# A change to a kernel

A Trainium2 kernel in Tile. Each change is traced through the code before it is run; then its result is given, and at the end why.

## The inputs

From the reference program:

~~~python
D_MODEL = 1024
BATCH = 1
SEQ = 256
DEPTH = 1
GDN_HEADS = 8
GDN_DK = 128
GDN_DV = 128
GDN_CONV = 4
GDN_CHUNK = 64
MLA_HEADS = 8
MLA_Q_RANK = 384
MLA_KV_RANK = 256
MLA_NOPE = 128
MLA_ROPE = 64
MLA_V = 128
ROPE_THETA = 10000.0
Q_BLOCK = 128
D_FF = 2816
FFN_CONV = 3
EPS = 1e-6
SPLIT_SIZES = (
    3 * GDN_HEADS * GDN_DK if GDN_DK == GDN_DV else 2 * GDN_HEADS * GDN_DK + GDN_HEADS * GDN_DV,
    GDN_HEADS * GDN_DV,
    GDN_HEADS,
    GDN_HEADS,
    MLA_Q_RANK,
    MLA_KV_RANK,
    MLA_ROPE,
    D_MODEL,
    D_MODEL,
)
D_IN = sum(SPLIT_SIZES)
SSD_EXPAND = 2
SSD_D_INNER = SSD_EXPAND * D_MODEL
SSD_HEAD_DIM = 64
SSD_N_HEADS = SSD_D_INNER // SSD_HEAD_DIM
SSD_N_GROUPS = 4
SSD_D_STATE = 128
SSD_CONV = 4
SSD_CHUNK = 128
SSD_CONV_DIM = SSD_D_INNER + 2 * SSD_N_GROUPS * SSD_D_STATE
ATT_HEAD_DIM = 64
ATT_N_HEADS = D_MODEL // ATT_HEAD_DIM
ATT_N_KV = 4
ATT_WINDOW = 128
ATT_BLOCK = 128
ATT_SCALE = ATT_HEAD_DIM ** -0.5
ROPE_THETA_2 = 500000.0
def setup_inputs(seed=0):
    out = dict(first_inputs(seed))
    for name, value in second_inputs(seed + 1).items():
        if name != "x":
            out[name + "_2"] = value
    return out
def setup_inputs(seed=0):
    import zlib
    import numpy as np
    out = dict(_drawn_inputs(seed))
    spreads = {}
    factors = {'mla_q_norm_g': 5.277,
     'mla_kv_norm_g': 2.962,
     'conv_b_2': 3.19,
     'ssd_norm_g_2': 3.843,
     'q_norm_g_2': 7.802,
     'k_norm_g_2': 8.0,
     'sinks_2': 52.976,
     'norm2_g_2': 2.867,
     'b_router_group_2': 7.979,
     'b_router_expert_2': 5.308}
    for name, (base, spread) in spreads.items():
        noise = np.random.default_rng([zlib.crc32(name.encode()), seed]).standard_normal(out[name].shape)
        drawn = base * np.exp(spread * noise) if base else spread * noise
        out[name] = __import__('jax').numpy.asarray(drawn.astype(out[name].dtype))
    for name, factor in factors.items():
        out[name] = (out[name] * factor).astype(out[name].dtype)
    return out
~~~

## The kernel

This version passes the check below. Parts that the changes do not touch are left out, as marked.

~~~python
# ... lines 1 to 5 stand in the diff
from concourse import mybir
from concourse._compat import with_exitstack
F = mybir.dt.float32
R = mybir.dt.float32r
I32 = mybir.dt.int32
AF = mybir.ActivationFunctionType
OP = mybir.AluOpType
AX = mybir.AxisListType
PSUM = bass.MemoryType.PSUM
EPS = 1e-6
BIG = -float(2.0 ** 100)
MAGIC = float(0x5F3759DF)
def _consts():
    p = np.arange(128)
    f32 = np.float32
    parts = {}
    parts["ident"] = np.eye(128, dtype=f32)
    parts["tri"] = (p[:, None] <= p[None, :]).astype(f32)
    parts["stri"] = (p[:, None] < p[None, :]).astype(f32)
    parts["ones"] = np.ones((128, 128), f32)
    negt = np.where(p[:, None] > p[None, :], f32(BIG), f32(0)).astype(f32)
    parts["negt"] = negt
    parts["negc"] = negt.T
    parts["negp"] = np.where(p[None, :] <= p[:, None], f32(BIG), f32(0)).astype(f32)
    lev = []
    for s in (1, 2, 4, 8, 16, 32, 64):
        j, i = p[:, None], p[None, :]
        lev.append(((i // (2 * s) == j // (2 * s)) & (i % (2 * s) >= s) & (j % (2 * s) < s)).astype(f32))
    parts["lev"] = np.concatenate(lev, axis=1)
    perm = np.zeros((128, 128), f32)
    perm[(p // 64) * 64 + (p % 64 + 32) % 64, p] = 1.0
    parts["perm"] = perm
    inv = (10000.0 ** (-np.arange(32, dtype=f32) / f32(32))).astype(f32)
    ang = (np.arange(256, dtype=f32)[None, :] * inv[p % 32][:, None]).astype(f32)
    parts["cos"] = np.cos(ang).astype(f32)
    parts["sin"] = (np.sin(ang) * np.where(p % 64 < 32, -1.0, 1.0)[:, None]).astype(f32)
    invf = (500000.0 ** (-np.arange(0, 16, 2, dtype=f32) / f32(16))).astype(f32)
    parts["invf"] = np.tile(invf[None, :], (128, 1))
    parts["iota"] = np.tile(np.arange(32, dtype=f32)[None, :], (128, 1))
    fold = np.zeros((128, 64), f32)
    fold[p, (p // 64) * 32 + p % 32] = 1.0
    parts["fold"] = fold
    parts["iota64"] = np.tile(np.arange(64, dtype=f32)[None, :], (128, 1))
    parts["sel"] = ((p[:, None] % 32 == np.arange(32)[None, :]) & (p[:, None] < 64)).astype(f32)
    parts["desc"] = np.tile((8 - np.arange(8, dtype=f32))[None, :], (128, 1))
    return parts
_C = _consts()
_SETS = {
    "consts": ("ident", "tri", "stri", "ones", "invf", "iota", "fold", "iota64", "sel", "desc"),
    "consts1": ("lev", "perm", "cos", "sin"),
# ... lines 56 to 61 stand in the diff
        self.dbg = dbg or {}
        self.flip = 0
    def pools(self):
        tc, e = self.tc, self.ctx.enter_context
# ... lines 66 to 72 stand in the diff
        c, b = next((c, b) for c, b in ((32, 26), (128, 5), (256, 4)) if w <= c)
        return self.tp.tile([128, c], dt, name=name, tag=f"t{c}", bufs=b)[:, :w]
    def G(self, tag, bufs, name=None, dt=F):
        return self.ph.tile([128, 512], dt, name=name or tag, tag=tag, bufs=bufs)[:, :]
# ... lines 77 to 83 stand in the diff
        self.nc.sync.dma_start(t, self.a[key])
        at = 0
        for k in _SETS[key]:
            w = _C[k].shape[1]
            self.c[k] = t[:, at:at + w]
            at += w
    def dump(self, key, ap, sl=None):
        if key in self.dbg:
            d = self.dbg[key]
            self.nc.sync.dma_start(d if sl is None else sl(d), ap)
    def rsqrt(self, v, n, name="rs"):
        nc = self.nc
        y, t = self.T(n, name), self.T(n, name + "t")
        nc.vector.tensor_scalar(y.bitcast(I32), v.bitcast(I32), -0.5, MAGIC, op0=OP.mult, op1=OP.add)
        for _ in range(3):
            nc.vector.scalar_tensor_tensor(t, y, -0.5, y, op0=OP.mult, op1=OP.mult)
            nc.vector.tensor_tensor(t, t, v, op=OP.mult)
            nc.vector.scalar_tensor_tensor(y, t, 1.5, y, op0=OP.add, op1=OP.mult)
        return y
    def rstd(self, ssq, n, scale, eps=EPS, name="rs"):
        v = self.T(n, name + "v")
        self.nc.vector.tensor_scalar(v, ssq, scale, eps, op0=OP.mult, op1=OP.add)
        return self.rsqrt(v, n, name)
    def softplus(self, x, n):
# ... lines 108 to 110 left out
        nc.scalar.activation(e, m, AF.Exp, scale=-1.0)
        nc.vector.tensor_scalar(s, e, 2.0, None, op0=OP.add)
        nc.vector.reciprocal(s, s)
        nc.vector.tensor_tensor(s, s, e, op=OP.mult)
        nc.vector.tensor_tensor(s2, s, s, op=OP.mult)
        nc.vector.tensor_scalar(p, s2, 1.0 / 15, 1.0 / 13, op0=OP.mult, op1=OP.add)
        for d in (11, 9, 7, 5, 3, 1):
            nc.vector.tensor_tensor(p, p, s2, op=OP.mult)
            nc.vector.tensor_scalar(p, p, 1.0 / d, None, op0=OP.add)
# ... lines 120 to 126 stand in the diff
        raw = raw[:, :n].rearrange("p (a b) -> p a b", a=a)
        self.nc.sync.dma_start(raw, src)
        return raw
    def parts(self, w):
        nc = self.nc
        _, a, b = w.shape
        out = []
        for nm in ("whi", "wlo"):
            t = self.wp.tile([128, 1024], R, name=nm, tag=nm, bufs=self.NHL)
            out.append(t[:, :a * b].rearrange("p (a b) -> p a b", a=a))
        nc.scalar.activation(out[0], w, AF.Copy)
        nc.vector.tensor_tensor(out[1], w, out[0].bitcast(F), op=OP.subtract)
        return out
    def parts4(self, w):
        nc = self.nc
        _, a, b, c = w.shape
        out = []
        for nm in ("whi", "wlo"):
            t = self.wp.tile([128, 1024], R, name=nm, tag=nm, bufs=self.NHL)
            out.append(t[:, :a * b * c].rearrange("p (a b c) -> p a b c", a=a, b=b))
        nc.scalar.activation(out[0], w, AF.Copy)
        nc.vector.tensor_tensor(out[1], w, out[0].bitcast(F), op=OP.subtract)
        return [t.rearrange("p a b c -> p a (b c)") for t in out]
    def split(self, src, hi, lo, scale=None):
        nc = self.nc
        if scale is None:
            nc.scalar.activation(hi, src, AF.Copy)
            nc.vector.tensor_tensor(lo, src, hi.bitcast(F), op=OP.subtract)
        else:
            nc.scalar.activation(hi, src, AF.Copy, scale=scale)
            nc.vector.scalar_tensor_tensor(lo, src, scale, hi.bitcast(F), op0=OP.mult, op1=OP.subtract)
    def mm3(self, out, a, b, first, last):
        mm = self.nc.tensor.matmul
        mm(out, a[0], b[0], start=first, stop=False)
        mm(out, a[0], b[1], start=False, stop=False)
        mm(out, a[1], b[0], start=False, stop=last)
    def feat(self, out, w, x, m=128):
        nk = w[0].shape[1]
        for k in range(nk):
            self.mm3(out, (w[0][:, k, :], w[1][:, k, :]), (x[0][:, k, :], x[1][:, k, :]), k == 0, k == nk - 1)
    def feat2(self, w, x, name="mm"):
        p = self.bank(name)
        for j in range(2):
            self.feat(p[:, j * 256:j * 256 + 256], self.parts(w[:, :, j * 128:j * 128 + 128]), x)
        return p
    def setup(self):
# ... lines 173 to 175 left out
        with self.tc.tile_pool(name="c0", bufs=1) as c0:
# ... lines 177 to 183 left out
        def rows(name, items):
            t = self.T(128, name)
            at, off = 0, {}
# ... lines 187 to 190 left out
            pt = self.bank()
            nc.tensor.transpose(pt[:, :at], t[:at, :], self.c["ident"][:at, :at])
            o = self.cst.tile([128, 128], F, name=name + "T")
# ... lines 194 to 240 left out
    def norm_t(self, x, g, name):
        nc = self.nc
        rs = self.row_rstd(x, name)
        hi, lo = self.U8(name + "hi", R), self.U8(name + "lo", R)
# ... lines 245 to 276 left out
        nc.vector.scalar_tensor_tensor(out if out is not None else y, t, 1.0, y, op0=OP.add, op1=OP.mult)
    def gdn_scalars(self, h):
        nc, a = self.nc, self.a
        w = self.fetch(a["w_in"][0].rearrange("(k p) n -> p k n", p=128)[:, :, 4096:4112], 8, 16)
        p = self.bank("mm")
        self.feat(p[:16, :256], self.parts(w), h)
        ab = self.T(256, "ab")
        nc.vector.tensor_copy(ab[:16, :], p[:16, :256])
        pt = self.bank()
        for t in range(2):
            nc.tensor.transpose(pt[:, t * 16:t * 16 + 16], ab[:16, t * 128:t * 128 + 128], self.c["ident"][:16, :16])
        ptv = pt[:, :32].rearrange("p (t c) -> p t c", t=2)
        x = self.T(16, "dx").rearrange("p (t h) -> p t h", t=2)
        bias = self.b["gdn_dt_bias"][:, None, :].to_broadcast([128, 2, 8])
        nc.vector.tensor_tensor(x, ptv[:, :, 0:8], bias, op=OP.add)
        bt = self.gs.tile([128, 2, 8], F, name="beta")
        nc.scalar.activation(bt, ptv[:, :, 8:16], AF.Tanh, scale=0.5)
        nc.vector.tensor_scalar(bt, bt, 0.5, 0.5, op0=OP.mult, op1=OP.add)
        sp = self.softplus(x.rearrange("p t h -> p (t h)"), 16)
        ea = self.T(8, "ea")
        nc.scalar.activation(ea, self.b["gdn_a_log"], AF.Exp)
        gl = self.gs.tile([128, 2, 8], F, name="glog")
        nc.vector.scalar_tensor_tensor(gl, sp.rearrange("p (t h) -> p t h", t=2), -1.0,
                                       ea[:, None, :].to_broadcast([128, 2, 8]), op0=OP.mult, op1=OP.mult)
        pc = self.bank()
        glf = gl.rearrange("p t h -> p (t h)")
        nc.tensor.matmul(pc[:, 0:16], self.c["tri"], glf, start=True, stop=True)
        nc.tensor.matmul(pc[:, 16:32], self.c["ones"], glf, start=True, stop=True)
        gc = self.gs.tile([128, 2, 8], F, name="gcum")
        ng = self.gs.tile([128, 2, 8], F, name="ngcum")
        eg = self.gs.tile([128, 2, 8], F, name="eg")
        kd = self.gs.tile([128, 2, 8], F, name="kd")
        gcf = gc.rearrange("p t h -> p (t h)")
        nc.vector.tensor_copy(gcf, pc[:, 0:16])
        nc.vector.tensor_scalar(ng, gc, -1.0, None, op0=OP.mult)
        nc.scalar.activation(eg, gc, AF.Exp)
        nc.vector.tensor_tensor(kd.rearrange("p t h -> p (t h)"), pc[:, 16:32], gcf, op=OP.subtract)
        nc.scalar.activation(kd, kd, AF.Exp)
        self.gd = dict(beta=bt, glog=gl, ng=ng, eg=eg, kd=kd)
        self.dump("glog", gl)
        self.dump("beta", bt)
    def gdn_proj(self, h, g):
        nc = self.nc
        win = self.a["w_in"][0].rearrange("(k p) n -> p k n", p=128)
        out = []
        for i in range(4):
            p = self.feat2(self.fetch(win[:, :, i * 1024 + g * 256:i * 1024 + g * 256 + 256], 8, 256), h)
            y = self.G("pr", 8)
            if i < 3:
                n0 = i * 8 + g * 2
                self.conv2(p, y, [[self.v["qkvw"][:, k * 24 + n:k * 24 + n + 1] for k in (3, 2, 1, 0)]
                                  for n in (n0, n0 + 1)])
                self.silu_half(y, 512)
            else:
                t = self.T(512, "th")
                nc.scalar.activation(t, p, AF.Tanh, scale=0.5)
                nc.vector.scalar_tensor_tensor(y, t, 1.0, p, op0=OP.add, op1=OP.mult)
            out.append(y)
        return out
    def gdn_group(self, g, proj):
        nc, c, mm = self.nc, self.c, self.nc.tensor.matmul
        qT, kT, vT, gate = proj
# ... lines 339 to 356 left out
        rs = self.rstd(ssq, 8, 1.0, name="grs")
# ... lines 358 to 426 left out
        for hh in range(2):
# ... lines 428 to 433 left out
        for hh in range(2):
            w, s = ws[:, hh * 256:hh * 256 + 128], ws[:, hh * 256 + 128:hh * 256 + 256]
            u = 2 * hh + 1
            mm(wS[:, hh * 256:hh * 256 + 128], w, s, start=True, stop=True)
            mm(wS[:, hh * 256 + 128:hh * 256 + 256], qT[:, sl(u)], s, start=True, stop=True)
# ... lines 439 to 442 left out
        for hh in range(2):
            nc.scalar.activation(qs[:, hh * 128:hh * 128 + 128], wSv[:, hh, 1, :], AF.Copy,
                                 scale=col(gd["eg"], 2 * hh + 1))
        po = self.bank()
        for u in U:
            mm(po[:, sl(u)], aT[:, sl(u)], uu[:, sl(u)], start=True, stop=True)
        o = self.G("gd", self.NGD, "oo")
        ov = o.rearrange("p (h t d) -> p h t d", h=2, t=2)
        pov = po.rearrange("p (h t d) -> p h t d", h=2, t=2)
        nc.scalar.activation(ov[:, :, 0, :], pov[:, :, 0, :], AF.Copy)
        nc.vector.tensor_tensor(ov[:, :, 1, :], pov[:, :, 1, :], qs.rearrange("p (h d) -> p h d", h=2), op=OP.add)
        sq = self.T(4, "sq")
        nc.vector.tensor_scalar(sq, rs[:, 0:4], 128.0 ** -0.5, None, op0=OP.mult)
        oq = self.T(4, "oq")
        for u in U:
            nc.scalar.activation(junk[:, sl(u)], o[:, sl(u)], AF.Square, scale=sq[:, u:u + 1],
                                 accum_out=oq[:, u:u + 1])
        ro = self.rstd(oq, 4, 1.0 / 128, name="ors")
        nc.vector.tensor_tensor(ro, ro, sq, op=OP.mult)
        on = self.G("gd", self.NGD, "on")
        nc.vector.tensor_tensor(u3(on), u3(o), bc4(ro), op=OP.mult)
# ... lines 464 to 473 stand in the diff
        nc.vector.tensor_reduce(nm[:, 1:2], p[:, 128:384], axis=AX.X, op=OP.max)
        if sink is not None:
            nc.vector.tensor_scalar(nm, nm, scale, sink, op0=OP.mult, op1=OP.max)
# ... lines 477 to 483 stand in the diff
                             accum_out=sm[:, 1:2])
        if sink is not None:
            es = self.T(2, "es")
            nc.scalar.activation(es, nm, AF.Exp, bias=sink)
            nc.vector.tensor_tensor(sm, sm, es, op=OP.add)
# ... lines 489 to 499 stand in the diff
        win = self.a["w_in"][0].rearrange("(k p) n -> p k n", p=128)
        raw = []
        for i in range(3):
            cols = 256 if i < 2 else 192
            w = self.fetch(win[:, :, 4112 + i * 256:4112 + i * 256 + cols], 8, cols)
            y = self.T(512, "lat")
            if i < 2:
                nc.scalar.activation(y, self.feat2(w, h), AF.Copy)
            else:
                p = self.bank("mm")
                self.feat(p[:, 0:256], self.parts(w[:, :, 0:128]), h)
                self.feat(p[0:64, 256:512], self.parts(w[:, :, 128:192]), h)
                nc.scalar.activation(y[:, 0:256], p[:, 0:256], AF.Copy)
                kp = self.T(256, "kp")
                nc.vector.tensor_copy(kp[0:64, :], p[0:64, 256:512])
                nc.vector.tensor_copy(kp[64:128, :], p[0:64, 256:512])
                self.kpe = self.ml.tile([128, 256], F, name="kpe")
                self.rope1(kp, self.kpe)
            raw.append(y)
        at = lambda i: raw[i // 2][:, (i % 2) * 256:(i % 2) * 256 + 256]
        pn = self.bank()
        for i in range(5):
            sq = self.T(256, "lsq")
# ... lines 523 to 572 stand in the diff
            for k in range(2):
# ... lines 574 to 584 stand in the diff
            mm(ps[:, 0:128], qn[:, q0], kn[:, q0], start=True, stop=False)
            mm(ps[:, 0:128], qpe[r, 0:128], self.kpe[r, 0:128], start=False, stop=False)
            mm(ps[:, 0:128], self.identr, self.negcr, start=False, stop=True)
# ... lines 588 to 604 stand in the diff
        nc.scalar.activation(t, self.feat2(self.fetch(wbr[:, :, c0 + j * 256:c0 + j * 256 + 256], 8, 256), h),
                             AF.Tanh, scale=0.5)
        py = self.bank("mm")
        ws = [self.fetch(w[:, k0:k0 + 8, j * 256:j * 256 + 256], 8, 256) for k0 in range(0, nk, 8)]
        for i in range(2):
            for k0 in range(0, nk, 8):
                wt = self.parts(ws[k0 // 8][:, :, i * 128:i * 128 + 128])
                for k in range(8):
                    K = k0 + k
                    xk = x[0][K // 8][:, K % 8, :], x[1][K // 8][:, K % 8, :]
                    self.mm3(py[:, i * 256:i * 256 + 256], (wt[0][:, k, :], wt[1][:, k, :]), xk, K == 0, K == nk - 1)
        return t, py
    def merge_first(self, h, wbr, first):
        acc = self.U8("acc")
        for j in range(4):
            t, py = self.branch(h, wbr, *first, j)
            self.nc.vector.scalar_tensor_tensor(acc[:, 2 * j:2 * j + 2, :].rearrange("p a b -> p (a b)"), t, 1.0, py,
                                                op0=OP.add, op1=OP.mult)
        return acc
    def merge(self, x, h, wbr, acc, second, wout):
        nc = self.nc
        out = self.accum()
        late = None
        for j in range(4):
            if callable(second):
                t = second(j)
            else:
                t, py = self.branch(h, wbr, *second, j)
                nc.vector.scalar_tensor_tensor(t, t, 1.0, py, op0=OP.add, op1=OP.mult)
            nc.vector.tensor_tensor(t, t, acc[:, 2 * j:2 * j + 2, :].rearrange("p a b -> p (a b)"), op=OP.add)
            m = self.T(512, "mhi", R), self.T(512, "mlo", R)
            self.split(t, *m)
            if late:
                late()
            late = (lambda j, m: lambda: self.accum_mm(out, m, self.fetch(wout[:, 2 * j:2 * j + 2, :], 2, 1024),
                                                       j == 0, j == 3))(j, m)
# ... lines 641 to 647 stand in the diff
            for t in range(2):
                s = slice(k * 256 + t * 128, k * 256 + t * 128 + 128)
                for n in range(2):
                    c = slice(n * 512, n * 512 + 512)
                    self.mm3(out[2 * t + n], (m[0][:, s], m[1][:, s]), (wt[0][:, 0, c], wt[1][:, 0, c]),
                             first and k == 0, last and k == 1)
    def accum_add(self, x, out, scale):
        for i in range(4):
            xv = x[:, i // 2, (i % 2) * 512:(i % 2) * 512 + 512]
            self.nc.vector.scalar_tensor_tensor(xv, out[i], scale, xv, op0=OP.mult, op1=OP.add)
    def block1(self):
        tc, a = self.tc, self.a
# ... lines 660 to 695 stand in the diff
    def ffn(self, x, h):
        nc = self.nc
        w = self.a["w_up"][0].rearrange("(k p) n -> p k n", p=128)
        wd = self.a["w_down"][0].rearrange("(k p) n -> p k n", p=128)
        out = self.accum()
        late = None
        for j in range(11):
            ys = []
            for s in range(2):
                c0 = s * 2816 + j * 256
                p = self.feat2(self.fetch(w[:, :, c0:c0 + 256], 8, 256), h)
# ... lines 707 to 709 left out
                ys.append(y)
            self.silu_half(ys[0], 512)
            nc.gpsimd.tensor_tensor(ys[0], ys[0], ys[1], op=OP.mult)
            m = self.T(512, "mhi", R), self.T(512, "mlo", R)
            self.split(ys[0], *m)
            if late:
                late()
            late = (lambda j, m: lambda: self.accum_mm(out, m, self.fetch(wd[:, 2 * j:2 * j + 2, :], 2, 1024),
                                                       j == 0, j == 10))(j, m)
        late()
        self.accum_add(x, out, 1.0)
# ... lines 721 to 728 left out
    def final_norm(self, x):
        g = self.brow2("norm_final_g")
        rs = self.row_rstd(x, "nf")
# ... lines 732 to 737 left out
    def ssd_scalars(self, h):
# ... lines 739 to 744 left out
        pt = self.bank()
# ... lines 746 to 778 left out
    def ssd_group(self, h, g):
        nc, c, mm, sd = self.nc, self.c, self.nc.tensor.matmul, self.sd
# ... lines 781 to 783 left out
        for i in range(3):
            if i < 2:
                wt = self.fetch(w[:, :, 2048 + g * 512 + i * 256:2048 + g * 512 + i * 256 + 256], 8, 256)
                ns = (4 * g + 2 * i, 4 * g + 2 * i + 1)
            else:
                wt = self.wp.tile([128, 2048], F, name="raw", tag="raw", bufs=self.NRAW)
                wt = wt.rearrange("p (k n) -> p k n", k=8)
                for j in range(2):
                    c0 = 4096 + j * 512 + g * 128
# ... lines 793 to 829 left out
        cb = bc[:, 128:384]
# ... lines 831 to 841 left out
        yb = [self.bank(), self.bank()]
# ... lines 843 to 869 left out
        rs = self.rstd(ssq, 2, 1.0 / 2048, name="zrs")
        nc.vector.tensor_scalar(rs, rs, 0.5, None, op0=OP.mult)
# ... lines 872 to 891 left out
    def ssd_out(self, g, so, acc):
        nc = self.nc
        w = self.a["w_ssd_out_2"][0].rearrange("(k p) n -> p k n", p=128)
        for half in range(2):
            raw = self.fetch(w[:, 4 * g:4 * g + 4, half * 512:half * 512 + 512], 4, 512)
            for j in range(2):
                wt = self.parts(raw[:, :, j * 256:j * 256 + 256])
# ... lines 899 to 910 left out
    def tokmm(self, x, w, nk, n0, n, kstep, evac):
        banks = [self.bank("mm") for _ in range(2)]
        for k0 in range(0, nk, kstep):
            kk = min(kstep, nk - k0)
            raw = self.fetch(w[:, k0:k0 + kk, n0:n0 + n], kk, n)
            for k1 in range(0, kk, 2):
                wt = self.parts(raw[:, k1:k1 + 2, :])
# ... lines 918 to 954 left out
    def head_norm(self, p, nh, g, out, t):
# ... lines 956 to 962 left out
        rs = self.rstd(ssq, nh, 1.0 / 64, name="hrs")
# ... lines 964 to 975 left out
    def swa_kv(self, h):
        nc = self.nc
        self.vv = self.gs.tile([128, 2, 256], F, name="vv2")
# ... lines 979 to 996 left out
    def swa_q(self, h, n):
# ... lines 998 to 1005 left out
        for j in range(2):
# ... lines 1007 to 1013 left out
            out.append(o)
        return out
    def swa_pair(self, qT, hp):
        nc, mm = self.nc, self.nc.tensor.matmul
        g = hp // 2
        po = self.bank()
        for i in range(2):
            r = slice(i * 64, i * 64 + 64)
            ps = self.bank()
            mm(ps[:, 0:128], qT[r, 0:128], self.kT[r, g, 0:128], start=True, stop=False)
            mm(ps[:, 0:128], self.identr, self.negcr, start=False, stop=True)
            mm(ps[:, 128:384], qT[r, 128:256], self.kT[r, g, 0:256], start=True, stop=False)
            mm(ps[:, 128:256], self.identr, self.negpr, start=False, stop=False)
            mm(ps[:, 256:384], self.identr, self.negcr, start=False, stop=True)
            hd = 2 * hp + i
            eT = self.attend(ps, 64.0 ** -0.5, self.b["sinks_2"][:, hd:hd + 1])
            mm(po[0:64, i * 256:i * 256 + 256], self.vv[:, 0, g * 64:g * 64 + 64], eT[:, 0:256], start=True, stop=False)
            mm(po[0:64, i * 256 + 128:i * 256 + 256], self.vv[:, 1, g * 64:g * 64 + 64], eT[:, 256:384],
               start=False, stop=True)
        for i in range(2):
            r = slice(i * 64, i * 64 + 64)
            self.split(po[0:64, i * 256:i * 256 + 256], self.ao[0][r, hp, :], self.ao[1][r, hp, :])
        if "swa" in self.dbg:
            o = self.T(256, "dbw")
            for i in range(2):
                nc.vector.tensor_copy(o[i * 64:i * 64 + 64, :], po[0:64, i * 256:i * 256 + 256])
            self.dump("swa", o, lambda d: d[:, hp * 256:hp * 256 + 256])
    def block2(self, x):
# ... lines 1042 to 1049 stand in the diff
            self.gs = es.enter_context(tc.tile_pool(name="gs2", bufs=1))
            self.rope2()
            self.ssd_scalars(h)
            self.swa_kv(h)
            self.ao = self.U8("aohi", R), self.U8("aolo", R)
            ys = self.U8("yssd")
            late = None
            for g in range(4):
# ... lines 1058 to 1060 left out
                if late:
                    self.ssd_out(*late)
                late = (g, so, ys)
# ... lines 1064 to 1066 left out
            self.ssd_out(*late)
            acc = self.merge_first(h, self.win2(), (7712, wt("w_attn_out_2"), ([self.ao[0]], [self.ao[1]]), 8))
            def second(j):
                c0 = 6688 + j * 256
                t = self.T(512, "mt")
                nc.scalar.activation(t, self.feat2(self.fetch(self.win2()[:, :, c0:c0 + 256], 8, 256), h),
                                     AF.Tanh, scale=0.5)
# ... lines 1074 to 1076 left out
            self.merge(x, h, None, acc, second, wt("w_out_2"))
            self.dump("x4", x)
    def h2_parts(self, x):
        nc = self.nc
        g = self.brow2("norm2_g_2")
        rs = self.row_rstd(x, "n4")
        v = lambda t: t.rearrange("p (t a) b -> p t (a b)", t=2)
        hi, lo = v(self.U8("h2hi", R)), v(self.U8("h2lo", R))
# ... lines 1085 to 1117 left out
    def route(self, hT):
        nc, c, mm = self.nc, self.c, self.nc.tensor.matmul
# ... lines 1120 to 1163 left out
        A = self.T(128, "rA")
# ... lines 1165 to 1188 left out
        nc, mm = self.nc, self.nc.tensor.matmul
# ... lines 1190 to 1217 left out
        raw = self.ph.tile([128, 2048], F, name="raw2", tag="raw2", bufs=self.NRAW2)
        raw = raw.rearrange("p (a b) -> p a b", a=a)
        self.nc.sync.dma_start(raw, src)
        return raw
    def moe(self, x, h2):
        nc, a, c, mm = self.nc, self.a, self.c, self.nc.tensor.matmul
# ... lines 1224 to 1228 left out
        gathered, zs, py = {}, {}, {}
        ring = [0]
        def up(n):
            zz = self.T(512, "zz")
            for i in range(2):
                e = 2 * n + i
                pz = self.bank("mm")
                for k0 in range(0, 8, 4):
                    if k0 == 0:
                        raw = self.wp.tile([128, 2048], F, name="raw", tag="raw", bufs=self.NRAW)
                    else:
                        raw = self.ph.tile([128, 2048], F, name="raw2", tag="raw2", bufs=self.NRAW2)
                    raw = raw.rearrange("p (k s n) -> p k s n", k=4, s=2)
                    nc.sync.dma_start(raw[:, :, 0, :], wg[e][:, k0:k0 + 4, :])
                    nc.sync.dma_start(raw[:, :, 1, :], wu[e][:, k0:k0 + 4, :])
                    rv = raw.rearrange("p k s n -> p k (s n)")
                    for k1 in range(0, 4, 2):
                        wt = self.parts(rv[:, k1:k1 + 2, :])
# ... lines 1247 to 1253 left out
        def down(n):
# ... lines 1255 to 1266 left out
            for i in range(2):
                j = 2 * pr + i
                hi, lo = pads[:, j, 0], pads[:, j, 1]
                o = slice(j * 32, j * 32 + 32)
                self.split(hv[:, :, i * 32:i * 32 + 32], hi[:, :, o], lo[:, :, o])
                raw = (self.fetch if i else self.fetch2)(wd[2 * n + i], 2, 1024)
                for k in range(2):
                    wt = self.parts(raw[:, k:k + 1, :])
# ... lines 1275 to 1305 left out
    def overflow(self, x, h2):
        nc, a, c, mm = self.nc, self.a, self.c, self.nc.tensor.matmul
# ... lines 1308 to 1315 left out
        with tc.For_i(0, n) as _:
            nc.vector.tensor_scalar(base, base, 32.0, None, op0=OP.add)
            nc.vector.memset(ecnt, 0.0)
            with tc.For_i(0, 64) as e:
                raw = [self.wp.tile([128, 2048], F, name="raw", tag="raw", bufs=self.NRAW) for _ in range(3)]
# ... lines 1321 to 1350 left out
                for s in range(2):
                    for k in range(8):
                        mm(pz[:32, s * 256:s * 256 + 256], xT[:, k * 32:k * 32 + 32],
                           raw[s][:, k * 256:k * 256 + 256], start=k == 0, stop=k == 7)
                th = self.T(256, "xth")
                nc.scalar.activation(th[:32, :], pz[:32, 0:256], AF.Tanh, scale=0.5)
# ... lines 1357 to 1363 left out
                ps = self.bank()
                for t in range(2):
                    nc.tensor.transpose(ps[:32, t * 128:t * 128 + 128], SW[:, t * 32:t * 32 + 32], c["ident"])
                SWT = self.T(256, "xST")
                nc.vector.tensor_copy(SWT[:32, :], ps[:32, :256])
                for m in range(2):
                    py = self.bank()
                    for k in range(2):
                        mm(py[:32, :], hT[:, k * 32:k * 32 + 32],
                           raw[2][:, k * 1024 + m * 512:k * 1024 + m * 512 + 512], start=k == 0, stop=k == 1)
                    y = self.T(512, "xy")
                    nc.vector.tensor_copy(y[:32, :], py[:32, :])
                    for t in range(2):
                        po = self.bank()
                        mm(po, SWT[:32, t * 128:t * 128 + 128], y[:32, :], start=True, stop=True)
                        xv = x[:, t, m * 512:m * 512 + 512]
                        nc.vector.tensor_tensor(xv, xv, po, op=OP.add)
    def block3(self, x):
# ... lines 1382 to 1389 stand in the diff
            self.moe(x, h2)
            self.overflow(x, h2)
            self.nc.sync.dma_start(self.a["out"][0].rearrange("(t p) d -> p t d", p=128), x)
_NAMES = (
    "x", "norm_mix_g", "w_in", "conv_qkv_w", "gdn_a_log", "gdn_dt_bias", "gdn_norm_g", "mla_q_norm_g", "w_uq",
    "mla_kv_norm_g", "w_ukv", "w_o_gdn", "w_o_mla", "w_out", "norm_ffn_g", "w_up", "conv_ffn_w", "w_down",
# ... lines 1396 to 1401 left out
def tile_two_blocks(ctx: ExitStack, tc: tile.TileContext, aps):
# ... lines 1403 to 1408 left out
def kernel(**inputs):
    import concourse.bacc as bacc
    from concourse.bass_utils import run_bass_kernel_spmd
# ... lines 1412 to 1421 left out
~~~

## The check

Each version is built for the chip and then run in the instruction-level simulator with its race detector on. The run must end, and the outputs must be finite and agree with the reference within bounds. A version can fail by a data race, a semaphore race, a deadlock, NaN or inf, wrong values, a read of memory that it has not written, or a refusal by the build. The simulator fills memory that was never written with NaN and refuses most reads of bytes that still belong to an earlier tile. Tile gives a tile its slot at its first write; tiles of one tag take their slots in the order in which the code first writes them, while other ready work may be reordered; a deadlock over slots is found when the kernel is built.

## Change 1, to the kernel above

~~~diff
--- before.py
+++ after.py
@@ -1,5 +1,5 @@
 import math
-from contextlib import ExitStack
+from contextlib import ExitStack, contextmanager
 import numpy as np
 import concourse.bass as bass
 import concourse.tile as tile
@@ -56,6 +56,9 @@
     "consts0": ("negt", "negc", "negp"),
 }
 _CARR = {s: np.ascontiguousarray(np.concatenate([_C[k] for k in ks], axis=1)) for s, ks in _SETS.items()}
+PLAN1 = "G0 P1 L0 M0 A0 M1 A1 P2 ob0 G1 M2 A2 ob1 M3 A3 oa0 P3 G2 ob2 gb0 gb1 gb2 gb3 ob3 oa1 G3 cb0 ga0 ga1 ga2 ga3 oa2 oa3"
+def pair(t, j):
+    return t[:, 2 * j:2 * j + 2, :].rearrange("p a b -> p (a b)")
 class Kern:
     def __init__(self, ctx, tc, aps, dbg=None):
         self.ctx, self.tc, self.nc, self.a = ctx, tc, tc.nc, aps
@@ -66,7 +69,21 @@
         self.cst = e(tc.tile_pool(name="cst", bufs=1))
         self.tp = e(tc.tile_pool(name="tp", bufs=1))
         self.wp = e(tc.tile_pool(name="wp", bufs=1))
-        self.ps = e(tc.tile_pool(name="ps", bufs=1, space=PSUM))
+    def phase(self, es, name, n512, banks):
+        e, tc = es.enter_context, self.tc
+        self.ph = e(tc.tile_pool(name=name, bufs=1))
+        self.ps = e(tc.tile_pool(name=name + "ps", bufs=1, space=PSUM))
+        self.n512, self.banks = n512, banks
+    def streams(self, *names):
+        at = self.tc.cur_priority
+        self.rank = {n: at + 20000 * i for i, n in enumerate(names)}
+        self.tc.cur_priority = at + 20000 * len(names)
+    @contextmanager
+    def on(self, name):
+        tc = self.tc
+        keep, tc.cur_priority = tc.cur_priority, self.rank[name]
+        yield
+        self.rank[name], tc.cur_priority = tc.cur_priority, keep
     def T(self, w, name, dt=F):
         if w > 256:
             return self.ph.tile([128, 512], dt, name=name, tag="t512", bufs=self.n512)[:, :w]
@@ -77,7 +94,7 @@
     def U8(self, name, dt=F):
         return self.tp.tile([128, 8, 256], dt, name=name, tag="u8", bufs=7)
     def bank(self, name="sm"):
-        return self.ps.tile([128, 512], F, name=name, tag=name, bufs={"mm": 3, "sm": 5}[name])
+        return self.ps.tile([128, 512], F, name=name, tag=name, bufs=self.banks[name])
     def consts(self, key, pool):
         n = _CARR[key].shape[1]
         t = pool.tile([128, n], F, name=key)
@@ -120,7 +137,7 @@
         nc.vector.scalar_tensor_tensor(p, p, 2.0, s, op0=OP.mult, op1=OP.mult)
         nc.vector.scalar_tensor_tensor(p, x, 0.0, p, op0=OP.max, op1=OP.add)
         return p
-    NRAW, NHL = 5, 3
+    NRAW, NHL = 4, 3
     def fetch(self, src, a, b):
         n = a * b
         raw = self.wp.tile([128, 2048], F, name="raw", tag="raw", bufs=self.NRAW)
@@ -464,10 +481,11 @@
         pt = turned(on)
         of = self.G("gd", self.NGD, "of")
         nc.vector.scalar_tensor_tensor(of, pt, self.v["gdn"], gate, op0=OP.mult, op1=OP.mult)
-        f = lambda t: t[:, 2 * g:2 * g + 2, :].rearrange("p h t -> p (h t)")
-        self.split(of, f(self.oa[0]), f(self.oa[1]))
+        out = self.T(512, "ofhi", R), self.T(512, "oflo", R)
+        self.split(of, *out)
         self.dump("o_a", of, lambda d: d[:, g * 512:g * 512 + 512])
-    def attend(self, p, scale, sink=None):
+        return out
+    def attend(self, p, scale, sink=None, bank="sm"):
         nc = self.nc
         nm = self.T(2, "nm")
         nc.vector.tensor_reduce(nm[:, 0:1], p[:, 0:128], axis=AX.X, op=OP.max)
@@ -477,7 +495,7 @@
             nc.vector.tensor_scalar(nm, nm, -1.0, None, op0=OP.mult)
         else:
             nc.vector.tensor_scalar(nm, nm, -scale, None, op0=OP.mult)
-        e = self.T(512, "pe")
+        e = self.ph.tile([128, 384], F, name="pe", tag="pe", bufs=3)
         sm = self.T(2, "sm")
         nc.scalar.activation(e[:, 0:128], p[:, 0:128], AF.Exp, scale=scale, bias=nm[:, 0:1], accum_out=sm[:, 0:1])
         nc.scalar.activation(e[:, 128:384], p[:, 128:384], AF.Exp, scale=scale, bias=nm[:, 1:2],
@@ -489,11 +507,11 @@
         nc.vector.reciprocal(sm, sm)
         nc.vector.tensor_scalar(e[:, 0:128], e[:, 0:128], sm[:, 0:1], None, op0=OP.mult)
         nc.vector.tensor_scalar(e[:, 128:384], e[:, 128:384], sm[:, 1:2], None, op0=OP.mult)
-        pt = self.bank()
+        pt = self.bank(bank)
         for i in range(3):
             nc.tensor.transpose(pt[:, i * 128:i * 128 + 128], e[:, i * 128:i * 128 + 128], self.c["ident"])
-        eT = self.T(512, "pT")
-        nc.scalar.activation(eT[:, :384], pt[:, :384], AF.Copy)
+        eT = self.ph.tile([128, 384], F, name="pT", tag="pe", bufs=3)
+        nc.scalar.activation(eT, pt[:, :384], AF.Copy)
         return eT
     def mla_latent(self, h):
         nc, c = self.nc, self.c
@@ -523,50 +541,53 @@
             nc.scalar.activation(sq, at(i), AF.Square)
             o = pn[:, 0:256] if i < 3 else pn[:, 256:512]
             nc.tensor.matmul(o, c["ones"], sq, start=i in (0, 3), stop=i in (2, 4))
-        v = self.T(512, "lv")
-        nc.vector.tensor_scalar(v[:, 0:256], pn[:, 0:256], 1.0 / 384, EPS, op0=OP.mult, op1=OP.add)
-        nc.vector.tensor_scalar(v[:, 256:512], pn[:, 256:512], 1.0 / 256, EPS, op0=OP.mult, op1=OP.add)
-        rs = self.rsqrt(v, 512, "lrs")
-        hi = self.ml.tile([128, 5, 256], R, name="lathi")
-        lo = self.ml.tile([128, 5, 256], R, name="latlo")
+        rs = []
+        for i, n in enumerate((384, 256)):
+            v = self.T(256, "lv")
+            nc.vector.tensor_scalar(v, pn[:, i * 256:i * 256 + 256], 1.0 / n, EPS, op0=OP.mult, op1=OP.add)
+            rs.append(self.rsqrt(v, 256, "lrs"))
+        a8 = self.U8("lata", R)
+        b2 = self.ml.tile([128, 2, 256], R, name="latb")
+        hi = [a8[:, i, :] for i in range(5)]
+        lo = [a8[:, 5 + i, :] for i in range(3)] + [b2[:, i, :] for i in range(2)]
         for i in range(5):
             g = self.v["gq"][:, i:i + 1] if i < 3 else self.v["gkv"][:, i - 3:i - 2]
-            r = rs[:, 0:256] if i < 3 else rs[:, 256:512]
+            r = rs[0 if i < 3 else 1]
             nc.vector.scalar_tensor_tensor(at(i), at(i), g, r, op0=OP.mult, op1=OP.mult)
-            self.split(at(i), hi[:, i, :], lo[:, i, :])
-        self.lat = (hi, lo)
-    def rope1(self, x, out):
-        nc = self.nc
-        p = self.bank()
+            self.split(at(i), hi[i], lo[i])
+        self.latq = a8[:, 0:3, :], a8[:, 5:8, :]
+        self.latkv = a8[:, 3:5, :], b2
+    def rope1(self, x, out, bank="sm"):
+        nc = self.nc
+        p = self.bank(bank)
         nc.tensor.matmul(p[:, :256], self.c["perm"], x, start=True, stop=True)
         t = self.T(256, "rp")
         nc.vector.tensor_tensor(t, p[:, :256], self.c["sin"], op=OP.mult)
         nc.vector.tensor_tensor(out, x, self.c["cos"], op=OP.mult)
         nc.vector.tensor_tensor(out, out, t, op=OP.add)
-    def mla_pair(self, g, wkv):
-        nc, mm = self.nc, self.nc.tensor.matmul
-        hi, lo = self.lat
+    def mla_proj(self, g):
+        nc = self.nc
+        xq, xkv = self.latq, self.latkv
+        tile = lambda n, w: self.ph.tile([128, 512], F, name=n, tag="aq", bufs=self.NAQ)[:, :w]
         wuq = self.a["w_uq"][0].rearrange("(k p) n -> p k n", p=128)
         rv = self.fetch(wuq[:, :, g * 384:g * 384 + 384], 3, 384).rearrange("p k (h c) -> p k h c", h=2)
-        xq = (hi[:, 0:3, :], lo[:, 0:3, :])
-        xkv = (hi[:, 3:5, :], lo[:, 3:5, :])
         p = self.bank("mm")
         for j in range(2):
             self.feat(p[:, j * 256:j * 256 + 256], self.parts(rv[:, :, j, 0:128]), xq)
-        qn = self.T(512, "qn")
+        qn = tile("qn", 512)
         nc.scalar.activation(qn, p, AF.Copy)
         p = self.bank("mm")
-        wpe = self.parts4(rv[:, :, :, 128:192])
-        self.feat(p[:, 0:256], wpe, xq)
+        self.feat(p[:, 0:256], self.parts4(rv[:, :, :, 128:192]), xq)
         qp = self.T(256, "qp")
         nc.scalar.activation(qp, p[:, 0:256], AF.Copy)
         qpe = self.T(256, "qpe")
-        self.rope1(qp, qpe)
-        wkv = self.parts(wkv)
+        self.rope1(qp, qpe, "mm")
+        w = self.a["w_ukv"][0].rearrange("(k p) n -> p k n", p=128)
+        wkv = self.parts(self.fetch(w[:, :, g * 512:g * 512 + 512], 2, 512))
         p = self.bank("mm")
         for j in range(2):
             self.feat(p[:, j * 256:j * 256 + 256], [x[:, :, j * 256:j * 256 + 128] for x in wkv], xkv)
-        kn = self.T(512, "kn")
+        kn = tile("kn", 512)
         nc.scalar.activation(kn, p, AF.Copy)
         p = self.bank("mm")
         for t in range(2):
@@ -574,11 +595,14 @@
                 wv = [x[:, k, :].rearrange("p (h s c) -> p h s c", h=2, s=2)[:, :, 1, :] for x in wkv]
                 xs = [x[:, k, t * 128:t * 128 + 128] for x in xkv]
                 self.mm3(p[:, t * 256:t * 256 + 256], xs, wv, k == 0, k == 1)
-        vv = self.T(512, "vv")
+        vv = tile("vv", 512)
         nc.scalar.activation(vv, p, AF.Copy)
-        po = self.bank()
+        return qn, qpe, kn, vv
+    def mla_attn(self, g, qn, qpe, kn, vv):
+        nc, mm = self.nc, self.nc.tensor.matmul
+        out = [self.ph.tile([128, 512], R, name=n, tag="ob", bufs=2) for n in ("obhi", "oblo")]
         for hh in range(2):
-            ps = self.bank()
+            ps = self.bank("at")
             q0, q1 = slice(hh * 256, hh * 256 + 128), slice(hh * 256 + 128, hh * 256 + 256)
             ka = slice(hh * 256, hh * 256 + 256)
             r = slice(hh * 64, hh * 64 + 64)
@@ -588,17 +612,53 @@
             mm(ps[:, 128:384], qn[:, q1], kn[:, ka], start=True, stop=False)
             mm(ps[:, 128:384], qpe[r, 128:256], self.kpe[r, 0:256], start=False, stop=False)
             mm(ps[:, 256:384], self.identr, self.negcr, start=False, stop=True)
-            eT = self.attend(ps, 192.0 ** -0.5)
-            o = po[:, hh * 256:hh * 256 + 256]
-            mm(o, vv[:, hh * 128:hh * 128 + 128], eT[:, 0:256], start=True, stop=False)
-            mm(po[:, hh * 256 + 128:hh * 256 + 256], vv[:, 256 + hh * 128:256 + hh * 128 + 128], eT[:, 256:384],
-               start=False, stop=True)
-        f = lambda t: t[:, 2 * g:2 * g + 2, :].rearrange("p h t -> p (h t)")
-        self.split(po, f(self.ob[0]), f(self.ob[1]))
-        if "o_b" in self.dbg:
-            o = self.T(512, "dbo")
-            nc.vector.tensor_copy(o, po)
-            self.dump("o_b", o, lambda d: d[:, g * 512:g * 512 + 512])
+            eT = self.attend(ps, 192.0 ** -0.5, bank="at")
+            po = self.bank("at")
+            mm(po[:, 0:256], vv[:, hh * 128:hh * 128 + 128], eT[:, 0:256], start=True, stop=False)
+            mm(po[:, 128:256], vv[:, 256 + hh * 128:256 + hh * 128 + 128], eT[:, 256:384], start=False, stop=True)
+            self.split(po[:, 0:256], out[0][:, ka], out[1][:, ka])
+            if "o_b" in self.dbg:
+                o = self.T(256, "dbo")
+                nc.vector.tensor_copy(o, po[:, 0:256])
+                self.dump("o_b", o, lambda d: d[:, g * 512 + hh * 256:g * 512 + hh * 256 + 256])
+        return out
+    def gate(self, h, wbr, c0, dst, js=range(4)):
+        for j in js:
+            p = self.feat2(self.fetch(wbr[:, :, c0 + j * 256:c0 + j * 256 + 256], 8, 256), h)
+            self.nc.scalar.activation(pair(dst, j), p, AF.Tanh, scale=0.5)
+    def out_part(self, w, g, o, acc):
+        raw = self.fetch(w[:, 2 * g:2 * g + 2, :], 2, 1024)
+        for j in range(4):
+            if j % 2 == 0:
+                wt = self.parts(raw[:, :, j * 256:j * 256 + 512])
+            p = self.bank("mm")
+            for i in range(2):
+                c = slice((j % 2) * 256 + i * 128, (j % 2) * 256 + i * 128 + 128)
+                for k in range(2):
+                    s = slice(k * 256, k * 256 + 256)
+                    self.mm3(p[:, i * 256:i * 256 + 256], (wt[0][:, k, c], wt[1][:, k, c]), (o[0][:, s], o[1][:, s]),
+                             k == 0, k == 1)
+            if g == 0:
+                self.nc.scalar.activation(pair(acc, j), p, AF.Copy)
+            else:
+                self.nc.vector.tensor_tensor(pair(acc, j), pair(acc, j), p, op=OP.add)
+    def gated(self, t, y, j, add=None):
+        nc = self.nc
+        nc.vector.scalar_tensor_tensor(pair(y, j), pair(t, j), 1.0, pair(y, j), op0=OP.add, op1=OP.mult)
+        if add is not None:
+            nc.vector.tensor_tensor(pair(y, j), pair(y, j), pair(add, j), op=OP.add)
+    def mix_out(self, x, y, w):
+        out = self.accum()
+        late = None
+        for j in range(4):
+            m = self.T(512, "mhi", R), self.T(512, "mlo", R)
+            self.split(y(j), *m)
+            if late:
+                late()
+            late = (lambda j, m: lambda: self.accum_mm(out, m, self.fetch(w[:, 2 * j:2 * j + 2, :], 2, 1024),
+                                                       j == 0, j == 3))(j, m)
+        late()
+        self.accum_add(x, out, 0.5)
     def branch(self, h, wbr, c0, w, x, nk, j):
         nc = self.nc
         t = self.T(512, "mt")
@@ -641,7 +701,7 @@
         late()
         self.accum_add(x, out, 0.5)
     def accum(self):
-        return [self.bank() for _ in range(4)]
+        return [self.bank(n) for n in (("at", "at", "sm", "sm") if "at" in self.banks else ("sm",) * 4)]
     def accum_mm(self, out, m, w, first, last):
         for k in range(2):
             wt = self.parts(w[:, k:k + 1, :])
@@ -660,36 +720,62 @@
         wt = lambda n: a[n][0].rearrange("(k p) n -> p k n", p=128)
         with ExitStack() as es:
             e = es.enter_context
-            self.ph = e(tc.tile_pool(name="ph1", bufs=1))
-            self.n512, self.NGD = 7, 9
+            self.phase(es, "ph1", 5, {"mm": 3, "sm": 3, "at": 2})
+            self.NGD, self.NAQ = 9, 5
             x = self.load_x4()
             self.setup()
             self.gs = e(tc.tile_pool(name="gs", bufs=1))
             self.ml = e(tc.tile_pool(name="ml", bufs=1))
             self.consts("consts1", self.ml)
             h = self.norm_t(x, self.v["g1"], "n1")
-            self.oa = self.U8("oahi", R), self.U8("oalo", R)
-            self.gdn_scalars(h)
-            proj = self.gdn_proj(h, 0)
-            self.mla_latent(h)
-            self.ob = self.U8("obhi", R), self.U8("oblo", R)
-            for g in range(4):
-                self.gdn_group(g, proj)
-                if g < 3:
-                    proj = self.gdn_proj(h, g + 1)
-                if g % 2 == 0:
-                    wkv2 = self.fetch(wt("w_ukv")[:, :, g * 512:g * 512 + 1024], 2, 1024)
-                self.mla_pair(g, wkv2[:, :, (g % 2) * 512:(g % 2) * 512 + 512])
-            one = lambda p: ([p[0]], [p[1]])
-            acc = self.merge_first(h, wt("w_in"), (5840, wt("w_o_mla"), one(self.ob), 8))
+            self.streams("chain", "attn", "fill")
+            ya, yb, ta, tb = None, None, None, None
+            proj, mla, oa, ob = {}, {}, {}, {}
+            win, woa, wob = wt("w_in"), wt("w_o_gdn"), wt("w_o_mla")
+            with self.on("chain"):
+                self.gdn_scalars(h)
+                proj[0] = self.gdn_proj(h, 0)
+            for step in PLAN1.split():
+                op, g = step[:-1], int(step[-1])
+                if op == "G":
+                    with self.on("chain"):
+                        oa[g] = self.gdn_group(g, proj.pop(g))
+                elif op == "A":
+                    with self.on("attn"):
+                        ob[g] = self.mla_attn(g, *mla.pop(g))
+                else:
+                    with self.on("fill"):
+                        if op == "P":
+                            proj[g] = self.gdn_proj(h, g)
+                        elif op == "L":
+                            self.mla_latent(h)
+                        elif op == "M":
+                            mla[g] = self.mla_proj(g)
+                        elif op == "oa":
+                            ya = ya or self.U8("ya")
+                            self.out_part(woa, g, oa.pop(g), ya)
+                        elif op == "ob":
+                            yb = yb or self.U8("yb")
+                            self.out_part(wob, g, ob.pop(g), yb)
+                        elif op == "ga":
+                            ta = ta or self.U8("ta")
+                            self.gate(h, win, 4816, ta, [g])
+                        elif op == "gb":
+                            tb = tb or self.U8("tb")
+                            self.gate(h, win, 5840, tb, [g])
+                        elif op == "cb":
+                            for j in range(4):
+                                self.gated(tb, yb, j)
             x = self.load_x()
-            self.merge(x, h, wt("w_in"), acc, (4816, wt("w_o_gdn"), one(self.oa), 8), wt("w_out"))
+            def y(j):
+                self.gated(ta, ya, j, yb)
+                return pair(ya, j)
+            self.mix_out(x, y, wt("w_out"))
             self.dump("x1", x)
         return x
     def block1b(self, x):
         with ExitStack() as es:
-            self.ph = es.enter_context(self.tc.tile_pool(name="ph2", bufs=1))
-            self.n512 = 14
+            self.phase(es, "ph2", 14, {"mm": 3, "sm": 5})
             h = self.norm_t(x, self.v["gf"], "n2")
             self.ffn(x, h)
             self.dump("x2", x)
@@ -1042,8 +1128,7 @@
         tc, a, nc = self.tc, self.a, self.nc
         wt = lambda n: a[n][0].rearrange("(k p) n -> p k n", p=128)
         with ExitStack() as es:
-            self.ph = es.enter_context(tc.tile_pool(name="ph3", bufs=1))
-            self.n512 = 24
+            self.phase(es, "ph3", 24, {"mm": 3, "sm": 5})
             self.final_norm(x)
             self.dump("x3", x)
             h = self.norm_t(x, self.v["g3"], "n3")
@@ -1382,8 +1467,8 @@
         tc = self.tc
         with ExitStack() as es:
             self.gs = es.enter_context(tc.tile_pool(name="gs3", bufs=1))
-            self.ph = es.enter_context(tc.tile_pool(name="ph4", bufs=1))
-            self.n512, self.NRAW2 = 13, 4
+            self.phase(es, "ph4", 13, {"mm": 3, "sm": 5})
+            self.NRAW2 = 4
             self.router_weights()
             h2, hT = self.h2_parts(x)
             self.route(hT)
~~~

### Trace

1. Hunks in order.
- Imports `contextmanager`; adds `PLAN1` and `pair`.
- The PSUM pool moves from kernel scope to each phase through `phase`. `streams`/`on` set `tc.cur_priority`.
- `bank` takes counts from `self.banks`; `NRAW` goes 5 to 4.
- `gdn_group` returns `ofhi/oflo` (tag `t512`). `attend` uses tag `pe` (3) and a chosen bank tag.
- `mla_latent` packs the latents into one `u8` tile plus `latb`; its rstd tiles become `t256`.
- `mla_pair` splits into `mla_proj` (tag `aq`, 5) and `mla_attn` (tag `ob`, 2; banks `at`).
- `gate`, `out_part`, `gated`, `mix_out` are new; `accum` takes two `at` and two `sm` banks in phase 1.
- `block1` is driven by the plan. The other blocks call `phase`.

2. PSUM count. Phase 1 has `{"mm": 3, "sm": 3, "at": 2}`, which is 8 banks; the others have 3 + 5 = 8. Each pool is entered on that block's ExitStack, so one is closed before the next opens. The first bank user, `setup`, comes after `self.phase(es, "ph1", ...)`. The 8 banks of 2 KiB fit.

3. SBUF. In phase 1, `t512` loses 2 × 2 KiB and `raw` 8 KiB. Gains: `pe` 3 × 1.5, `aq` 5 × 2, `ob` 2 × 2, together 18.5 KiB. The `ml` pool swaps 10 KiB of `lathi/latlo` for 2 KiB of `latb`. The net is −12 + 18.5 − 8 = −1.5 KiB. In phase 3, `pe` adds 4.5 KiB against 8 KiB less `raw`. Space does not grow.

4. Latent layout. `hi = a8[:, 0..4]` and `lo = a8[:, 5..7]` plus `b2[:, 0..1]`. `latq` is `a8[:, 0:3], a8[:, 5:8]`: high parts 0-2 with low parts 0-2. `latkv` is `a8[:, 3:5], b2`: 3-4 with 3-4. All ten slices are written by the loop's `split` before M0. No index is missed.

5. Do four `t256` slots carry the two rsqrt calls? First trip: `lv`, `lrs`, `lrst`. Second: the first `lrs` stays, then `lv`, `lrs`, `lrst`, exactly 4; the first `lv` and `lrst` end with the first call. `kp` and its `rp` are finished by `rope1` without needing anything later, and `lsq` ends at its matmul. This fits with nothing spare. Later `qpe` is held from M to A, one per pair; M1 needs `qp`, `rp`, `qpe` beside at most M0's `qpe`, and A0 precedes M1 in code.

6. `t512` has 5 slots. G0 leaves `ofhi/oflo` (2) until `oa0`. L0 needs three `lat` tiles: 2 + 3 = 5. Their readers are inside L0, whose former 512-wide `lv`, `lrs` are now `t256`, so no sixth is asked for. P2 runs with 2 held. G1 adds 2 (4 held); M2, A2, ob1, M3, A3 use no `t512`. `oa0` releases 2 before P3. G2 makes 4; `oa1` frees 2 before G3; `oa2 oa3` free the rest before `mix_out`. Temporaries in P and G therefore meet at most 2 held and 3 free. `conv2`, `load_x4` and part of `norm_t` are left out; whether any of them needs more than that cannot be told.

7. `pr` has 8 slots: proj 0 and proj 1 fill it; P2 needs proj 0's, freed by G0; P3 needs proj 1's, freed by G1. Both precede in the plan.

8. `ob` has 2 slots, and A1 stands before `ob0`. A0 fills both. A1's `split` must await their release by `ob0`, later in code. Is that a cycle? `ob0` reads A0's tiles and uses `raw`, `whi`, `wlo`, `mm` and `yb`. Ahead of it in those tags stand, last, M1, whose third `aq` tile waits for a release by A0's matmuls, and P2, which needs releases of steps before A1 and its own. A1 holds no tile of those tags: it uses `pe`, `t32`, `at`, `ob` and reads `aq`, `qpe`. With A1's first `po` stuck in one `at` bank, head 1 goes `ps`, `pt`, `po` through the other: each is read out before the next one. So `nm`, `sm`, `pe` and the `aq` tiles are all released without the split. `ob0` is then ready work, free to go ahead, after which A1's split gets its slots.

9. Same for later pairs. A2 waits on `ob1`; between stand only M2 (before A2) and nothing on A2's output. A3 waits on `ob2`; before `ob2` stand oa0, P3, G2, none reading `ob[3]`. M2's third `aq` tile waits for a release by A1's matmuls, which step 8 shows proceed. M3 is after `ob1`, so A2's split too can complete. No cycle forms.

10. Bank `sm` drops to 3. `mla_latent` takes `pn` and rope's bank in turn. `gdn_scalars` takes `pt`, then `pc`. In `gdn_group` the visible tail uses `wS`, `po` and the bank of `turned`, each evacuated in turn; the middle is left out, so its peak is not provable here. `mix_out` takes two `at` and two `sm`, within limits.

11. `u8` has 7 slots: n1 hi, lo, `lata`, `yb`, `tb`, `ya`, `ta` make 7. `lata` ends with M3, `tb` with `cb0`, and h ends with the last gate, so `load_x` can find a slot even if it takes one of these. The `tb` writes at `gb0` follow M3 in code.

12. `out_part` indices. j = 0 and 2 load `parts` of 2 × 512 = 1024 columns, the tile size. j = 1, i = 1: c = 384:512, output feature block 3, `pair(acc, 1)` half 1. j = 3, i = 1: columns 896:1024, block 7. k picks weight rows of head 2g + k and `o` columns k·256, the (head, token) layout that `of` and `obhi[:, ka]` have. g = 0 copies, later g add, one PSUM operand. `oa0` and `ob0` come first in their streams, so nothing unwritten is read.

13. Accumulation bits. Two groups share each `mm` bank, but i = 0 is finished before i = 1 starts; the Trainium skill's PSUM page says start clears bits, not data, so the first half stays. In `mla_attn`, `po[:, 0:256]` starts and `128:256` adds onto set columns, one head per bank. The two heads' tokens are now in separate banks.

14. Arithmetic. `gated(tb, yb, j)` runs after ob3 and gb3: (t+1)·yb. `y(j)` gives (ta+1)·ya + yb, then `mix_out` scales by 0.5, as `merge` did. Gate columns 4816 go with `w_o_gdn`, 5840 with `w_o_mla`, unchanged. `wkv` columns g·512 match the old halves.

15. Operand legality. `ofhi`, `obhi`, `lata` are fp32r written by the same `split`; `eT` stays fp32 with fp32 `vv`. GpSimd gets no PSUM operand. Priorities only reorder ready work; the dependencies through tiles are tracked by the framework.

16. Weighing. No printed line gives a fault. The riskiest change is slot pressure: A1 written before `ob0` with two `ob` slots, closed by `out_part` drawing on `mm`, `raw`, `u8` only and `mla_attn` taking its banks from `at` only. The remainder of the doubt is a build deadlock from three `sm` banks or five `t512` slots in lines left out. The forecast is a pass.

Verdict before the run: it passes the check (chance of passing: 75 in 100).

### Result

The version passed the check.

## Why change 1 passed

A near version deadlocked:

~~~text
DeadlockException: Deadlock detected!
Tile whi_1450 (needed by I-1452, InstActivation from kernel.py::154) is waiting for a slot of tag 'whi' (without tag= or offset=, a tile's tag is its name) of pool 'wp' (bufs=3); all of that tag's slots are held by whi_1397, whi_1410, whi_1426.
Tile sm_2081 (needed by I-2082, InstMatmult from kernel.py::364) is waiting for a slot of tag 'sm' (without tag= or offset=, a tile's tag is its name) of pool 'ph1ps' (bufs=3); all of that tag's slots are held by sm_1346, sm_2037, sm_2048.
[cut]
~~~

From that version to this one:

~~~diff
--- before.py
+++ after.py
@@ -542,8 +542,9 @@
             o = pn[:, 0:256] if i < 3 else pn[:, 256:512]
             nc.tensor.matmul(o, c["ones"], sq, start=i in (0, 3), stop=i in (2, 4))
-        v = self.T(512, "lv")
-        nc.vector.tensor_scalar(v[:, 0:256], pn[:, 0:256], 1.0 / 384, EPS, op0=OP.mult, op1=OP.add)
-        nc.vector.tensor_scalar(v[:, 256:512], pn[:, 256:512], 1.0 / 256, EPS, op0=OP.mult, op1=OP.add)
-        rs = self.rsqrt(v, 512, "lrs")
+        rs = []
+        for i, n in enumerate((384, 256)):
+            v = self.T(256, "lv")
+            nc.vector.tensor_scalar(v, pn[:, i * 256:i * 256 + 256], 1.0 / n, EPS, op0=OP.mult, op1=OP.add)
+            rs.append(self.rsqrt(v, 256, "lrs"))
         a8 = self.U8("lata", R)
         b2 = self.ml.tile([128, 2, 256], R, name="latb")
@@ -552,5 +553,5 @@
         for i in range(5):
             g = self.v["gq"][:, i:i + 1] if i < 3 else self.v["gkv"][:, i - 3:i - 2]
-            r = rs[:, 0:256] if i < 3 else rs[:, 256:512]
+            r = rs[0 if i < 3 else 1]
             nc.vector.scalar_tensor_tensor(at(i), at(i), g, r, op0=OP.mult, op1=OP.mult)
             self.split(at(i), hi[i], lo[i])
~~~

The tightest place is `mla_latent` under `self.phase(es, "ph1", 5, {"mm": 3, "sm": 3, "at": 2})`. `T` sends a width above 256 to tag `t512`, here five slots. Each of the three `lat` tiles lives until its own last `split`, after both `rsqrt` calls, and `PLAN1` puts G0 before L0, so `ofhi` and `oflo` stay until `oa0`. That is 3 + 2 = 5: full. `v = self.T(256, "lv")` and `self.rsqrt(v, 256, "lrs")` move `lv`, `lrs` and `lrst` to `t256`, whose four slots hold the first `lrs` plus the second call's three.

In the near version those three were 512 wide. With the `lat` tiles they need six `t512` slots, eight with G0's pair, so the latents cannot finish. The printed part of the message names `whi` and `sm`, not `t512`. Likely `sm_1346` is `pn`, unread because its consumer has no slot, and the `whi` tiles wait behind the unfinished latents.

In the kernel before the change the same 512-wide lines were safe: `n512` was 7, and the GDN outputs went to `U8` tiles, so six fitted. The rule, that a tile waits until a slot of its tag is free, comes from the message; the counts come from the code.

On a chip. No chip run of this version is shown, and a pass in the simulator leaves that open.

The trace in hindsight. The forecast was right. Step 6 decided it: 2 + 3 = 5 `t512` tiles, with the rsqrt tiles moved off the tag; step 5's four `t256` slots recount correctly. Step 9 is false where it says "A2 waits on `ob1`; between stand only M2 (before A2)": the plan prints `A2 ob1`, so nothing stands between. Its conclusion is unaffected. Step 16 ranked the `ob` slots as riskiest, while the near run broke at the latents that step 6 had closed. Its "drawing on `mm`, `raw`, `u8` only" is also false: `out_part` calls `parts`, which takes `whi` and `wlo`, as step 8 says. The pass settles the doubts over the left-out users of `t512`, `sm` and `u8` in steps 6, 10 and 11, as far as this build and simulator run go; those steps rested on unseen lines.

To carry over. When a change cuts a tag's slots and also keeps new long-lived tiles in that tag, count the tiles alive together at the tightest function, the temporaries of the helpers it calls included.
